# A change to a kernel

A Trainium2 kernel in Tile for eight cores. Each change is traced through the code before it is run; then its result is given, and at the end why.

## The inputs

From the reference program:

~~~python
D_MODEL = 1024
BATCH = 1
SEQ = 256
DEPTH = 2
EXPAND = 2
MIX_W = EXPAND * D_MODEL
A_W = MIX_W // 2
B_W = MIX_W - A_W
POOL_WINDOWS = (2, 4, 8, 16)
POOL_GROUPS = len(POOL_WINDOWS)
POOL_CH = A_W // POOL_GROUPS
CONV_K = 31
IN0_W = A_W + 2 * B_W + MIX_W
HEAD_DIM = 64
N_HEADS = D_MODEL // HEAD_DIM
ATT_W = N_HEADS * HEAD_DIM
IN1_W = 4 * ATT_W
MOBA_BLOCK = 256
MOBA_TOPK = 3
Q_CHUNK = 32
N_EVEN = (DEPTH + 1) // 2
N_ODD = DEPTH // 2
EPS = 1e-6
kernel_name = "hybrid_pool_conformer_moba_block"
_drawn_inputs = setup_float32
def setup_float32(seed: int = 0) -> dict:
    key = jax.random.key(0)
    ks = jax.random.split(key, 20)
    f32 = jnp.float32
    nrm = lambda k, shape, scale: jax.random.normal(k, shape, f32) * scale
    return {
        "x": nrm(ks[0], (BATCH, SEQ, D_MODEL), 1.0),
        "norm0_g": 1.0 + nrm(ks[1], (N_EVEN, D_MODEL), 0.05),
        "w_in0": nrm(ks[2], (N_EVEN, D_MODEL, IN0_W), D_MODEL ** -0.5),
        "pool_w": nrm(ks[3], (N_EVEN, POOL_GROUPS, POOL_CH, POOL_CH), POOL_CH ** -0.5),
        "pool_scale": 1.0 + nrm(ks[4], (N_EVEN, A_W), 0.1),
        "conv_w": nrm(ks[5], (N_EVEN, CONV_K, B_W), CONV_K ** -0.5),
        "conv_b": nrm(ks[6], (N_EVEN, B_W), 0.02),
        "cnorm_g": 1.0 + nrm(ks[7], (N_EVEN, B_W), 0.05),
        "cnorm_b": nrm(ks[8], (N_EVEN, B_W), 0.02),
        "w_out0": nrm(ks[9], (N_EVEN, MIX_W, D_MODEL), 0.5 * MIX_W ** -0.5),
        "norm1_g": 1.0 + nrm(ks[10], (N_ODD, D_MODEL), 0.05),
        "w_in1": nrm(ks[11], (N_ODD, D_MODEL, IN1_W), D_MODEL ** -0.5),
        "q_norm_g": 1.0 + nrm(ks[12], (N_ODD, HEAD_DIM), 0.05),
        "k_norm_g": 1.0 + nrm(ks[13], (N_ODD, HEAD_DIM), 0.05),
        "w_out1": nrm(ks[14], (N_ODD, ATT_W, D_MODEL), 0.5 * ATT_W ** -0.5),
    }
def setup_float32(seed=0):
    import zlib
    import numpy as np
    out = dict(_drawn_inputs(seed))
    spreads = {}
    factors = {'norm0_g': 3.293,
     'pool_scale': 3.115,
     'conv_b': 8.0,
     'cnorm_g': 7.703,
     'cnorm_b': 8.0,
     'norm1_g': 6.1,
     'q_norm_g': 8.0,
     'k_norm_g': 8.0}
    for name, (base, spread) in spreads.items():
        noise = np.random.default_rng([zlib.crc32(name.encode()), seed]).standard_normal(out[name].shape)
        drawn = base * np.exp(spread * noise) if base else spread * noise
        out[name] = __import__('jax').numpy.asarray(drawn.astype(out[name].dtype))
    for name, factor in factors.items():
        out[name] = (out[name] * factor).astype(out[name].dtype)
    return out
def setup_inputs():
    return {k: jnp.asarray(v).astype(jnp.bfloat16) for k, v in setup_float32(0).items()}
~~~

## The kernel

This version passes the check below.

~~~python
import numpy as np
import ml_dtypes
from concourse import mybir
import concourse.bass as bass
F16 = mybir.dt.float16
BF = mybir.dt.bfloat16
F32 = mybir.dt.float32
ALU = mybir.AluOpType
ACT = mybir.ActivationFunctionType
AX = mybir.AxisListType
CORES = ("core_a", "core_b", "hbm")
EPS = 1e-6
SC = 16.0
NEG = -1e30
def input_shard_spec():
    return {
        "pool_w": (None, ("core_a", "core_b"), None, "hbm"),
        "pool_scale": (None, CORES),
        "conv_w": (None, None, CORES),
        "conv_b": (None, CORES),
        "cnorm_g": (None, CORES),
        "cnorm_b": (None, CORES),
        "w_out0": (None, None, CORES),
        "norm1_g": (None, CORES),
        "w_out1": (None, None, CORES),
    }
def _constants():
    bf = ml_dtypes.bfloat16
    pool = np.zeros((4, 256, 256), np.float32)
    for g, w in enumerate((2, 4, 8, 16)):
        for t in range(256):
            lo = max(t + 1 - w, 0)
            pool[g, lo:t + 1, t] += 1.0 / (t + 1 - lo)
            pool[g, t, t] -= 1.0
    slopes = np.exp2(-8.0 * np.arange(1, 17, dtype=np.float32) / 16).astype(np.float32)
    ab = slopes[:, None] * np.arange(256, dtype=np.float32)[None, :]
    hi = ab.astype(bf)
    mid = (ab - hi.astype(np.float32)).astype(bf)
    lo_ = (ab - hi.astype(np.float32) - mid.astype(np.float32)).astype(bf)
    row = np.stack([hi, mid, lo_], 0).reshape(3, 8, 512).transpose(1, 0, 2).copy()
    return pool.astype(np.float16), row
def kernel(tc, ins, outs):
    nc = tc.nc
    out = outs[0]
    pool_np, row_np = _constants()
    pm_d = nc.inline_tensor(pool_np, name="cst_pm")
    row_d = nc.inline_tensor(row_np, name="cst_row")
    V, A, P, G, S = nc.vector, nc.scalar, nc.tensor, nc.gpsimd, nc.sync
    with tc.sbuf_pool(name="sb", bufs=1) as sb, tc.psum_pool(name="ps", bufs=7) as pp, \
            tc.psum_pool(name="pw", bufs=1) as pwp:
        def T(shape, dt, name):
            return sb.tile(shape, dt, name=name)
        def PS(shape, dt=F32):
            return pp.tile(shape, dt, name="psum", tag="psum")
        stall = T([128, 8, 4], F32, "stall")
        s1all = T([128, 8, 2], F32, "s1all")
        ya_all = [T([128, 8, 128], F16, f"ya_all{n}") for n in range(2)]
        yb_all = [T([128, 8, 128], F16, f"yb_all{n}") for n in range(2)]
        h1 = [T([128, 8, 128], F16, f"h1_{n}") for n in range(2)]
        y1all = [T([128, 8, 128], F16, f"y1all{n}") for n in range(2)]
        oall = [T([128, 8, 128], BF, f"oall{n}") for n in range(2)]
        bufs = [stall, s1all] + ya_all + yb_all + h1 + y1all + oall
        with tc.collective(replica_groups=[list(range(8))], shared_outs=[b[:] for b in bufs], sems=len(bufs)) as cc, \
                tc.manual_schedule():
            sems = list(cc.sems)
            def gather(dst, src, spread=False):
                r = sems.pop()
                if spread:
                    inc = cc.remote_dma_broadcast_einops(dst[:], src, remote_sem=r, repeat="R (a k) f -> S (R a) k f", sizes={"k": 8})
                else:
                    inc = cc.remote_dma_broadcast_einops(dst[:], src, remote_sem=r, repeat="R p f -> S p R f")
                cc.wait_inc(r, inc, acquire=[dst[:]])
            hs = [slice(0, 128), slice(128, 256)]
            c1 = [slice(0, 1), slice(1, 2)]
            xt = T([128, 2, 1024], BF, "xt")
            xr = ins["x"][0].rearrange("(n p) d -> p n d", p=128)
            S.dma_start(out=xt[:, :, 0:512], in_=xr[:, :, 0:512])
            pid = S.partition_id()
            rows_a = T([8, 128], BF, "rows_a")
            A.dma_start(out=rows_a[:], in_=ins["norm0_g"][0].rearrange("(k p) -> k p", p=128))
            A.dma_start(out=xt[:, :, 512:1024], in_=xr[:, :, 512:1024])
            rows_b = T([31, 128], BF, "rows_b")
            A.dma_start(out=rows_b[:], in_=ins["conv_w"][0])
            A.preload_act_table_set("silu_and_others")
            wrm = T([128, 256], BF, "wrm")
            V.memset(wrm[:], 0.0)
            pdum = pwp.tile([128, 256], F32, name="pdum")
            def warm(n):
                for _ in range(n):
                    P.matmul(pdum[:], lhsT=wrm[:, 0:128], rhs=wrm[:], start=True, stop=True, skip_group_check=True)
            idf = T([128, 128], F32, "idf")
            G.memset(idf[:], 1.0)
            G.affine_select(out=idf[:], in_=idf[:], pattern=[[-1, 128]], compare_op=ALU.is_equal, fill=0.0, base=0, channel_multiplier=1)
            idb = T([128, 128], BF, "idb")
            V.tensor_copy(idb[:], idf[:])
            zi = T([128, 164], F16, "zi")
            V.memset(zi[:], 0.0)
            idh = zi[:, 30:158]
            V.tensor_copy(idh, idf[:])
            id4 = T([128, 32], BF, "id4")
            for q in range(4):
                sl = slice(q * 32, q * 32 + 32)
                V.tensor_copy(id4[sl, :], idf[sl, sl])
            nhalf = T([128, 2], F32, "nhalf")
            V.memset(nhalf[:], -0.5)
            win = ins["w_in0"][0].rearrange("(k p) (c n) -> p k c n", p=128, c=5)
            wb = T([128, 8, 2, 128], BF, "wb")
            for lo in (0, 4):
                for c in (1, 0):
                    S.dma_start(out=wb[:, lo:lo + 4, c], in_=win[:, lo:lo + 4, 1 + c, bass.ds(pid * 128, 128)])
            wa = T([128, 8, 256], BF, "wa")
            for lo in (0, 4):
                S.dma_start(out=wa[:, lo:lo + 4], in_=win[:, lo:lo + 4, 0, bass.ds((pid // 2) * 256, 256)])
            wz = T([128, 2, 8, 128], BF, "wz")
            for j in (1, 0):
                for lo in (0, 4):
                    S.dma_start(out=wz[:, j, lo:lo + 4], in_=win[:, lo:lo + 4, 3 + j, bass.ds(pid * 128, 128)])
                if j == 1:
                    pw = T([128, 2, 128], BF, "pw")
                    S.dma_start(out=pw[:], in_=ins["pool_w"][0, 0].rearrange("(j p) e -> p j e", p=128))
                    pm = T([128, 2, 256], F16, "pm")
                    S.dma_start(out=pm[:], in_=pm_d[bass.ds(pid // 2, 1)].rearrange("o (j p) t -> p (o j) t", p=128))
            wo0 = T([128, 2, 8, 128], BF, "wo0")
            win1 = ins["w_in1"][0].rearrange("(k p) (c n) -> p k c n", p=128, c=4)
            w1 = T([128, 4, 8, 128], BF, "w1")
            wo1 = T([128, 8, 128], BF, "wo1")
            alr = T([3, 512], BF, "alr")
            def load_wo0(j):
                S.dma_start(out=wo0[:, j], in_=ins["w_out0"][0, j * 1024:(j + 1) * 1024].rearrange("(p k) d -> p k d", k=8))
            def load_w1(c, lo, gate=True):
                if gate:
                    V.memset(w1[0:1, c, lo, 0:1], 0.0)
                S.dma_start(out=w1[:, c, lo:lo + 4], in_=win1[:, lo:lo + 4, c, bass.ds(pid * 128, 128)])
            load_wo0(1)
            load_wo0(0)
            S.dma_start(out=alr[:], in_=row_d[bass.ds(pid, 1)].rearrange("o r k -> r (o k)"))
            rows_c = T([7, 128], BF, "rows_c")
            def small(j):
                if j < 5:
                    G.dma_start(out=rows_c[j:j + 1, :], in_=ins[["conv_b", "cnorm_g", "cnorm_b", "pool_scale", "norm1_g"][j]][:, :])
                else:
                    G.dma_start(out=rows_c[j:j + 1, :].rearrange("o (h d) -> o h d", h=2), in_=ins[["q_norm_g", "k_norm_g"][j - 5]][:, :].unsqueeze(1).to_broadcast([1, 2, 64]))
            for j in range(7):
                small(j)
            warm(11)
            pss = PS([128, 8], BF)
            P.transpose(pss[:], rows_a[:], idb[0:8, 0:8])
            g0 = T([128, 8], F32, "g0")
            V.tensor_scalar(out=g0[:], in0=pss[:], scalar1=1.0 / SC, scalar2=None, op0=ALU.mult)
            ssq = T([128, 2, 2], F32, "ssq")
            junk = T([128, 4, 512], BF, "junk")
            hT = T([128, 8, 256], F16, "hT")
            pst = []
            for d in range(2):
                pst.append(PS([128, 4, 256], BF))
                for k in range(4):
                    for n in range(2):
                        P.transpose(pst[d][:, k, hs[n]], xt[:, n, (d * 4 + k) * 128:(d * 4 + k + 1) * 128], idb[:])
                if d == 0:
                    warm(2)
                    psw = PS([128, 4, 8])
                    for b in range(4):
                        for q in range(4):
                            P.matmul(psw[32 * q:32 * q + 32, b], lhsT=rows_b[:, 32 * b:32 * b + 32], rhs=idb[0:31, q:q + 29:4], start=True, stop=True, skip_group_check=True)
                for n in range(2):
                    A.activation(junk[:, 2 * d + n], xt[:, n, d * 512:(d + 1) * 512], ACT.Square, scale=1.0 / 256, accum_out=ssq[:, d, n:n + 1])
                for k in range(4):
                    kx = d * 4 + k
                    V.tensor_scalar(out=hT[:, kx], in0=pst[d][:, k], scalar1=g0[:, kx:kx + 1], scalar2=None, op0=ALU.mult)
            ms = T([128, 2], F32, "ms")
            V.scalar_tensor_tensor(out=ms[:], in0=ssq[:, 0], scalar=4 * EPS / (SC * SC), in1=ssq[:, 1], op0=ALU.add, op1=ALU.add)
            r0h = T([128, 2], F32, "r0h")
            G.tensor_tensor(out=r0h[:], in0=ms[:], in1=nhalf[:], op=ALU.pow)
            pidg = G.partition_id()
            xc = T([128, 2, 128], BF, "xc")
            G.tensor_copy(xc[:], xt[:, :, bass.ds(pidg * 128, 128)])
            mkq = T([128, 4, 128], BF, "mkq")
            G.memset(mkq[:], 0.0)
            G.affine_select(out=mkq[:, 2:4], in_=mkq[:, 2:4], pattern=[[0, 2], [1, 128]], compare_op=ALU.is_ge, fill=NEG, base=0, channel_multiplier=-1)
            mqk = T([128, 2, 2, 128], BF, "mqk")
            G.memset(mqk[:], 0.0)
            G.affine_select(out=mqk[:, :, 1], in_=mqk[:, :, 1], pattern=[[0, 2], [-1, 128]], compare_op=ALU.is_ge, fill=NEG, base=0, channel_multiplier=1)
            w4 = T([128, 8, 4], BF, "w4")
            V.tensor_copy(w4[:].rearrange("p i b -> p b i"), psw[:])
            dg = T([128, 32, 32], BF, "dg")
            def diag(lo, hi):
                V.tensor_tensor(out=dg[:, lo:hi], in0=id4[:].unsqueeze(1).to_broadcast([128, hi - lo, 32]), in1=w4[:].rearrange("p i b -> p (i b)")[:, lo:hi].unsqueeze(2).to_broadcast([128, hi - lo, 32]), op=ALU.mult)
            pbb = [PS([128, 2, 128]) for n in range(2)]
            for k in range(4):
                for n in range(2):
                    P.matmul(pbb[n][:], lhsT=hT[:, k, hs[n]], rhs=wb[:, k], start=(k == 0), stop=False, skip_group_check=True)
            for c in (1, 0):
                for k in range(4, 8):
                    for n in range(2):
                        P.matmul(pbb[n][:, c], lhsT=hT[:, k, hs[n]], rhs=wb[:, k, c], start=False, stop=(k == 7), skip_group_check=True)
            pu = [PS([128, 284]) for b in range(4)]
            diag(0, 32)
            th = T([128, 2, 128], F32, "th")
            uT = T([128, 2, 128], F16, "uT")
            for n in range(2):
                A.activation(th[:, n], pbb[n][:, 1], ACT.Tanh, scale=r0h[:, c1[n]])
            for n in range(2):
                V.tensor_scalar(out=th[:, n], in0=th[:, n], scalar1=1.0, scalar2=r0h[:, c1[n]], op0=ALU.add, op1=ALU.mult)
                V.tensor_tensor(out=uT[:, n], in0=pbb[n][:, 0], in1=th[:, n], op=ALU.mult)
            psa = []
            def aproj(j, lo, hi):
                if lo == 0:
                    psa.append(PS([128, 256]))
                for k in range(lo, hi):
                    P.matmul(psa[j][:], lhsT=wa[:, k, j * 128:(j + 1) * 128], rhs=hT[:, k], start=(k == 0), stop=(k == 7))
            warm(3)
            u4 = T([128, 4, 284], F16, "u4")
            for b in range(4):
                for n in range(2):
                    for q in range(4):
                        sl = slice(q, 158) if n == 0 else slice(30, 156 + q)
                        lo = 0 if n == 0 else 158 - q
                        P.matmul(pu[b][32 * q:32 * q + 32, lo:lo + sl.stop - sl.start], lhsT=uT[:, n, 32 * b:32 * b + 32], rhs=zi[:, sl], start=True, stop=True, skip_group_check=True)
                if b % 2 == 0:
                    V.tensor_copy(u4[:, b], pu[b][:, 0:284])
                else:
                    A.copy(u4[:, b], pu[b][:, 0:284])
            psr = PS([128, 256])
            for n in range(2):
                P.matmul(psr[:, hs[n]], lhsT=r0h[:, c1[n]].to_broadcast([128, 128]), rhs=idf[:], start=True, stop=True)
            rb = T([128, 256], F32, "rb")
            psv = PS([128, 7], BF)
            P.transpose(psv[:], rows_c[:], idb[0:7, 0:7])
            vec = T([128, 7], F32, "vec")
            V.tensor_copy(vec[:], psv[:])
            aproj(0, 0, 4)
            pc = [PS([128, 128]) for n in range(2)]
            for n in range(2):
                for i in range(8):
                    for b in range(4):
                        P.matmul(pc[n][32 * b:32 * b + 32, :], lhsT=dg[:, 4 * i + b], rhs=u4[:, b, 4 * i + n * 128:4 * i + n * 128 + 128], start=(i == 0), stop=(i == 7), skip_group_check=True)
            c16 = T([128, 2, 128], F16, "c16")
            V.tensor_scalar(out=c16[:, 0], in0=pc[0][:], scalar1=vec[:, 0:1], scalar2=None, op0=ALU.add)
            A.activation(c16[:, 1], pc[1][:], ACT.Identity, bias=vec[:, 0:1])
            pcT = [PS([128, 128], F16) for n in range(2)]
            st = T([128, 2, 2], F32, "st")
            cj = T([128, 2, 128], BF, "cj")
            for n in range(2):
                P.transpose(pcT[n][:], c16[:, n], idh)
            aproj(0, 4, 8)
            for n in range(2):
                A.activation(cj[:, n], pcT[n][:], ACT.Square, accum_out=st[:, 1, c1[n]])
            for n in (1, 0):
                V.tensor_reduce(out=st[:, 0, c1[n]], in_=pcT[n][:], axis=AX.X, op=ALU.add)
            gather(stall, st[:].rearrange("p a b -> p (a b)"))
            V.tensor_scalar(out=rb[:], in0=psr[:], scalar1=2.0, scalar2=None, op0=ALU.mult)
            cng, cnb, psc, g1, qkg = (T([128, 1], F32, nm) for nm in ("cng", "cnb", "psc", "g1", "qkg"))
            V.tensor_scalar(out=cng[:], in0=vec[:, 1:2], scalar1=32.0, scalar2=None, op0=ALU.mult)
            V.tensor_copy(cnb[:], vec[:, 2:3])
            V.tensor_scalar(out=psc[:], in0=vec[:, 3:4], scalar1=2.0 / SC, scalar2=None, op0=ALU.mult)
            V.tensor_copy(g1[:], vec[:, 4:5])
            V.scalar_tensor_tensor(out=qkg[:], in0=vec[:, 5:6], scalar=0.125, in1=vec[:, 6:7], op0=ALU.mult, op1=ALU.mult)
            load_w1(0, 0)
            load_w1(0, 4)
            load_w1(1, 0)
            z = T([128, 2, 256], F32, "z")
            sz = T([128, 2, 256], F32, "sz")
            tot = T([128, 2, 2], F32, "tot")
            qv = T([128, 1, 2], F32, "qv")
            vv = T([128, 2], F32, "vv")
            mean = T([128, 2], F32, "mean")
            rs = T([128, 2], F32, "rs")
            ln = T([128, 2, 128], F16, "ln")
            yb = T([128, 2, 128], F32, "yb")
            y = T([128, 2, 256], F16, "y")
            a16 = T([128, 2, 256], F16, "a16")
            psz = {}
            def zproj(j):
                psz[j] = PS([128, 256])
                for k in range(8):
                    P.matmul(psz[j][:], lhsT=wz[:, j, k], rhs=hT[:, k], start=(k == 0), stop=(k == 7))
            def zact(j):
                V.tensor_tensor(out=z[:, j], in0=psz[j][:], in1=rb[:], op=ALU.mult)
                A.activation(sz[:, j], z[:, j], ACT.Silu)
            zproj(1)
            zact(1)
            A.copy(a16[:, 0], psa[0][:])
            V.tensor_reduce(out=tot[:].rearrange("p a b -> p (a b)"), in_=stall[:].rearrange("p r f -> p f r"), axis=AX.X, op=ALU.add)
            V.scalar_tensor_tensor(out=qv[:, 0], in0=tot[:, 0], scalar=-1.0 / 1024, in1=tot[:, 0], op0=ALU.mult, op1=ALU.mult)
            V.tensor_scalar(out=mean[:], in0=tot[:, 0], scalar1=1.0 / 1024, scalar2=None, op0=ALU.mult)
            V.tensor_tensor(out=vv[:], in0=qv[:, 0], in1=tot[:, 1], op=ALU.add)
            V.tensor_scalar(out=vv[:], in0=vv[:], scalar1=0.0, scalar2=1024 * EPS, op0=ALU.max, op1=ALU.add)
            G.tensor_tensor(out=rs[:], in0=vv[:], in1=nhalf[:], op=ALU.pow)
            aproj(1, 0, 8)
            A.copy(a16[:, 1], psa[1][:])
            zproj(0)
            zact(0)
            b16 = T([128, 2, 128], F16, "b16")
            psb = []
            for n in range(2):
                psb.append(PS([128, 128]))
                for j in range(2):
                    P.matmul(psb[n][:], lhsT=a16[:, j, hs[n]], rhs=pw[:, j], start=(j == 0), stop=(j == 1))
            for n in range(2):
                V.tensor_scalar(out=ln[:, n], in0=pcT[n][:], scalar1=mean[:, c1[n]], scalar2=rs[:, c1[n]], op0=ALU.subtract, op1=ALU.mult)
                pt = PS([128, 128], F16)
                P.transpose(pt[:], ln[:, n], idh)
                A.activation(yb[:, n], pt[:], ACT.Silu, scale=cng[:], bias=cnb[:])
            for n in range(2):
                V.scalar_tensor_tensor(out=y[:, 1, hs[n]], in0=yb[:, n], scalar=1.0 / SC, in1=sz[:, 1, hs[n]], op0=ALU.mult, op1=ALU.mult)
                gather(yb_all[n], y[:, 1, hs[n]], True)
            for n in range(2):
                V.tensor_scalar(out=b16[:, n], in0=psb[n][:], scalar1=r0h[:, c1[n]], scalar2=None, op0=ALU.mult)
            load_w1(1, 4)
            A.preload_act_table_set("natural_log_exp_and_others")
            psy = PS([128, 256])
            for n in range(2):
                P.matmul(psy[:], lhsT=b16[:, n], rhs=pm[:, n], start=(n == 0), stop=(n == 1))
            for n in range(2):
                V.scalar_tensor_tensor(out=y[:, 0, hs[n]], in0=psy[:, hs[n]], scalar=psc[:], in1=sz[:, 0, hs[n]], op0=ALU.mult, op1=ALU.mult)
                gather(ya_all[n], y[:, 0, hs[n]], True)
            load_w1(3, 0)
            load_w1(3, 4)
            idb16 = T([128, 128], BF, "idb16")
            V.tensor_scalar(out=idb16[:], in0=idf[:], scalar1=1.0 / SC, scalar2=None, op0=ALU.mult)
            onesf = T([128, 1], F32, "onesf")
            V.memset(onesf[:], 1.0)
            ones3 = T([3, 128], BF, "ones3")
            V.memset(ones3[:], 1.0)
            v16 = T([128, 2, 2, 65], F16, "v16")
            V.memset(v16[:, :, :, 64:65], 1.0)
            qT = T([128, 2, 2, 128], F16, "qT")
            V.memset(qT[:], 0.0)
            c40 = T([128, 2], F32, "c40")
            V.memset(c40[:, 0:1], 40.0)
            V.memset(c40[:, 1:2], -float(np.log(SC)))
            x1 = T([128, 256], F32, "x1")
            x1sq = T([128, 256], F32, "x1sq")
            h1c = T([128, 256], F16, "h1c")
            s1 = T([128, 2], F32, "s1")
            ps1 = []
            warm(4)
            for n in range(2):
                p = PS([128, 128])
                ps1.append(p)
                P.matmul(p[:], lhsT=xc[:, n], rhs=idb16[:], start=True, stop=False, skip_group_check=True)
                for k in range(8):
                    P.matmul(p[:], lhsT=wo0[:, 1, k], rhs=yb_all[n][:, k], start=False, stop=False, skip_group_check=True)
            warm(2)
            for n in range(2):
                p = ps1[n]
                for k in range(8):
                    P.matmul(p[:], lhsT=wo0[:, 0, k], rhs=ya_all[n][:, k], start=False, stop=(k == 7), skip_group_check=True)
                V.tensor_scalar(out=h1c[:, hs[n]], in0=p[:], scalar1=g1[:], scalar2=None, op0=ALU.mult)
                A.activation(x1sq[:, hs[n]], p[:], ACT.Square)
                gather(h1[n], h1c[:, hs[n]])
            ps2 = PS([128, 2])
            for n in range(2):
                P.matmul(ps2[:, c1[n]], lhsT=x1sq[:, hs[n]], rhs=onesf[:], start=True, stop=True)
            V.tensor_copy(s1[:], ps2[:])
            gather(s1all, s1[:])
            for c, lo in ((2, 0), (2, 4)):
                load_w1(c, lo)
            V.memset(wo1[0:1, 0, 0:1], 0.0)
            S.dma_start(out=wo1[:], in_=ins["w_out1"][0].rearrange("(p k) d -> p k d", k=8))
            for n in range(2):
                V.tensor_copy(x1[:, hs[n]], ps1[n][:])
            warm(12)
            t1 = T([128, 2], F32, "t1")
            et1 = T([128, 2], F32, "et1")
            lt = T([128, 2], F32, "lt")
            r1 = T([128, 2], F32, "r1")
            qsq = T([128, 2, 256], F32, "qsq")
            qm = T([128, 2, 4], F32, "qm")
            qr = T([128, 2, 4], F32, "qr")
            qk16 = T([128, 2, 2, 128], F16, "qk16")
            ex = T([128, 2, 128], F32, "ex")
            sz1 = T([128, 2, 128], F32, "sz1")
            kT = T([128, 256], F16, "kT")
            nm = T([128, 2, 2], BF, "nm")
            rl = T([128, 2, 2], F32, "rl")
            y1 = T([128, 2, 128], F16, "y1")
            y1T = T([128, 2, 128], F16, "y1T")
            o16 = T([128, 2, 128], BF, "o16")
            pT = [T([128, n + 1, 2, 128], F16, f"pT{n}") for n in range(2)]
            pq, pz, pv, pt, pS, pe, po, pf = ({} for _ in range(8))
            def row1():
                V.tensor_reduce(out=t1[:], in_=s1all[:].rearrange("p r f -> p f r"), axis=AX.X, op=ALU.add)
                V.tensor_scalar(out=t1[:], in0=t1[:], scalar1=1.0 / 1024, scalar2=EPS / (SC * SC), op0=ALU.mult, op1=ALU.add)
                V.tensor_scalar(out=et1[:], in0=t1[:], scalar1=EPS, scalar2=None, op0=ALU.mult)
                A.activation(lt[:], t1[:], ACT.Ln)
                A.activation(r1[:], lt[:], ACT.Exp, scale=-0.5)
            def qkproj(n):
                pq[n] = PS([128, 2, 128])
                for k in range(8):
                    P.matmul(pq[n][:], lhsT=h1[n][:, k], rhs=w1[:, 0:2, k], start=(k == 0), stop=(k == 7))
            def proj1(n, d, c):
                d[n] = PS([128, 128])
                for k in range(8):
                    P.matmul(d[n][:], lhsT=h1[n][:, k], rhs=w1[:, c, k], start=(k == 0), stop=(k == 7))
            def n_sq(n):
                A.activation(qsq[:, n], pq[n][:].rearrange("p a b -> p (a b)"), ACT.Square)
            def n_red(n):
                V.tensor_reduce(out=qm[:, n], in_=qsq[:, n].rearrange("p (a d) -> p a d", d=64), axis=AX.X, op=ALU.add)
            def n_ln(n):
                A.activation(qm[:, n], qm[:, n], ACT.Ln, scale=1.0 / 64, bias=et1[:, c1[n]])
            def n_exp(n):
                A.activation(qr[:, n], qm[:, n], ACT.Exp, scale=-0.5)
            def n_mul(n):
                V.tensor_tensor(
                    out=qk16[:, n].rearrange("p c (h d) -> p (c h) d", d=64),
                    in0=pq[n][:].rearrange("p c (h d) -> p (c h) d", d=64),
                    in1=qr[:, n].unsqueeze(2).to_broadcast([128, 4, 64]), op=ALU.mult)
            def qktr_pe(n):
                pt[n] = PS([128, 2, 128], F16)
                for a in range(2):
                    P.transpose(pt[n][:, a], qk16[:, n, a], idh)
            def qktr_ev(n):
                A.copy(kT[:, hs[n]], pt[n][:, 1])
                for h in range(2):
                    sl = slice(h * 64, h * 64 + 64)
                    V.tensor_scalar(out=qT[sl, n, h], in0=pt[n][sl, 0], scalar1=qkg[sl], scalar2=None, op0=ALU.mult)
            def s_pre(n):
                w = 128 * (n + 1)
                pS[n] = PS([128, 2, w])
                P.matmul(pS[n][:], lhsT=idb[:], rhs=mqk[:, :, 1 - n:2].rearrange("p h a b -> p h (a b)"), start=True, stop=False, skip_group_check=True)
                P.matmul(pS[n][:], lhsT=ones3[:], rhs=alr[:].rearrange("r (h k) -> r h k", h=2)[:, :, 0:w], start=False, stop=False, skip_group_check=True)
            def s_mm(n):
                for h in range(2):
                    P.matmul(pS[n][:, h], lhsT=qT[:, n, h], rhs=kT[:, 0:128 * (n + 1)], start=False, stop=(h == 1), skip_group_check=True)
            def s_max(n):
                V.tensor_reduce(out=nm[:, n], in_=pS[n][:], axis=AX.X, op=ALU.max, negate=True)
            def e_pre(n):
                pe[n] = PS([128, n + 1, 2, 128])
                P.matmul(pe[n][:].rearrange("p j h q -> p (j h) q"), lhsT=idb[:], rhs=mkq[:, 2 - 2 * n:4], start=True, stop=False, skip_group_check=True)
                for j in range(n + 1):
                    for h in range(2):
                        P.matmul(pe[n][:, j, h], lhsT=alr[:, h * 256 + j * 128:h * 256 + (j + 1) * 128], rhs=ones3[:], start=False, stop=False, skip_group_check=True)
            def e_mm(n):
                for j in range(n + 1):
                    P.matmul(pe[n][:, j], lhsT=kT[:, hs[j]], rhs=qT[:, n], start=False, stop=False, skip_group_check=True)
            def e_max(n):
                for j in range(n + 1):
                    for h in range(2):
                        P.matmul(pe[n][:, j, h], lhsT=nm[:, n, h:h + 1].to_broadcast([128, 128]), rhs=idb[:], start=False, stop=True, skip_group_check=True)
                A.activation(pT[n][:], pe[n][:], ACT.Exp)
            def vcopy(n):
                A.activation(v16[:, n, :, 0:64], pv[n][:].rearrange("p (h d) -> p h d", d=64), ACT.Copy, scale=r1[:, c1[n]])
            def zrelu(n):
                A.activation(ex[:, n], pz[n][:], ACT.Relu, scale=r1[:, c1[n]], bias=c40[:, 0:1])
            def zsig():
                A.activation(ex[:], ex[:], ACT.Exp, scale=-1.0, bias=c40[:, 0:1])
                A.activation(ex[:], ex[:], ACT.Ln, bias=1.0)
                A.activation(ex[:], ex[:], ACT.Exp, scale=-1.0, bias=c40[:, 1:2])
            def zmul(n):
                V.scalar_tensor_tensor(out=sz1[:, n], in0=pz[n][:], scalar=r1[:, c1[n]], in1=ex[:, n], op0=ALU.mult, op1=ALU.mult)
            def pvmm(n):
                po[n] = PS([128, 2, 65])
                for h in range(2):
                    for j in range(n + 1):
                        P.matmul(po[n][:, h], lhsT=pT[n][:, j, h], rhs=v16[:, j, h], start=(j == 0), stop=(j == n))
            def y1out(n):
                V.reciprocal(rl[:, n].unsqueeze(2), po[n][:, :, 64:65])
                for h in range(2):
                    V.scalar_tensor_tensor(out=y1[:, n, h * 64:(h + 1) * 64], in0=po[n][:, h, 0:64], scalar=rl[:, n, h:h + 1], in1=sz1[:, n, h * 64:(h + 1) * 64], op0=ALU.mult, op1=ALU.mult)
            def y1send(n):
                py = PS([128, 128], F16)
                P.transpose(py[:], y1[:, n], idh)
                V.tensor_copy(y1T[:, n], py[:])
                gather(y1all[n], y1T[:, n], True)
            def out_pre(n):
                pf[n] = PS([128, 128])
                P.matmul(pf[n][:], lhsT=x1[:, hs[n]], rhs=idf[:], start=True, stop=False)
            def outproj(n):
                for k in range(8):
                    P.matmul(pf[n][:], lhsT=y1all[n][:, k], rhs=wo1[:, k], start=False, stop=(k == 7))
                V.tensor_scalar(out=o16[:, n], in0=pf[n][:], scalar1=SC, scalar2=None, op0=ALU.mult)
                gather(oall[n], o16[:, n])
                S.dma_start(out=out[0, n * 128:(n + 1) * 128, :], in_=oall[n][:].rearrange("p r c -> p (r c)"))
            row1()
            qkproj(0)
            n_sq(0)
            n_red(0)
            qkproj(1)
            n_ln(0)
            n_sq(1)
            n_exp(0)
            n_red(1)
            n_mul(0)
            proj1(0, pz, 3)
            s_pre(0)
            e_pre(0)
            qktr_pe(0)
            proj1(1, pz, 3)
            n_ln(1)
            n_exp(1)
            n_mul(1)
            qktr_ev(0)
            qktr_pe(1)
            s_pre(1)
            s_mm(0)
            qktr_ev(1)
            e_mm(0)
            s_max(0)
            s_mm(1)
            zrelu(0)
            zrelu(1)
            s_max(1)
            e_max(0)
            proj1(0, pv, 2)
            vcopy(0)
            e_pre(1)
            e_mm(1)
            zsig()
            zmul(0)
            pvmm(0)
            y1out(0)
            e_max(1)
            proj1(1, pv, 2)
            vcopy(1)
            y1send(0)
            zmul(1)
            out_pre(0)
            out_pre(1)
            pvmm(1)
            y1out(1)
            y1send(1)
            warm(2)
            outproj(0)
            outproj(1)
~~~

## The check

Each version is built for the chip and then run in the instruction-level simulator with its race detector on. The run must end, and the outputs must be finite and agree with the reference within bounds. A version can fail by a data race, a semaphore race, a deadlock, NaN or inf, wrong values, a read of memory that it has not written, or a refusal by the build. The simulator fills memory that was never written with NaN and refuses most reads of bytes that still belong to an earlier tile. Tile gives a tile its slot at its first write; tiles of one tag take their slots in the order in which the code first writes them, while other ready work may be reordered; a deadlock over slots is found when the kernel is built.

## Change 1, to the kernel above

~~~diff
--- before.py
+++ after.py
@@ -103,6 +103,10 @@
                 V.tensor_copy(id4[sl, :], idf[sl, sl])
             nhalf = T([128, 2], F32, "nhalf")
             V.memset(nhalf[:], -0.5)
+            onesf = T([128, 1], F32, "onesf")
+            V.memset(onesf[:], 1.0)
+            ones3 = T([3, 128], BF, "ones3")
+            V.memset(ones3[:], 1.0)
             win = ins["w_in0"][0].rearrange("(k p) (c n) -> p k c n", p=128, c=5)
             wb = T([128, 8, 2, 128], BF, "wb")
             for lo in (0, 4):
@@ -134,14 +138,14 @@
             load_wo0(1)
             load_wo0(0)
             S.dma_start(out=alr[:], in_=row_d[bass.ds(pid, 1)].rearrange("o r k -> r (o k)"))
-            rows_c = T([7, 128], BF, "rows_c")
-            def small(j):
-                if j < 5:
-                    G.dma_start(out=rows_c[j:j + 1, :], in_=ins[["conv_b", "cnorm_g", "cnorm_b", "pool_scale", "norm1_g"][j]][:, :])
-                else:
-                    G.dma_start(out=rows_c[j:j + 1, :].rearrange("o (h d) -> o h d", h=2), in_=ins[["q_norm_g", "k_norm_g"][j - 5]][:, :].unsqueeze(1).to_broadcast([1, 2, 64]))
-            for j in range(7):
-                small(j)
+            load_w1(0, 0, False)
+            rows_d = T([1, 128], BF, "rows_d")
+            G.dma_start(out=rows_d[:], in_=ins["conv_b"][:, :])
+            rows_c = T([6, 128], BF, "rows_c")
+            for j, nm_ in enumerate(["cnorm_g", "cnorm_b", "pool_scale", "norm1_g"]):
+                G.dma_start(out=rows_c[j:j + 1, :], in_=ins[nm_][:, :])
+            for j, nm_ in enumerate(["q_norm_g", "k_norm_g"]):
+                G.dma_start(out=rows_c[4 + j:5 + j, :].rearrange("o (h d) -> o h d", h=2), in_=ins[nm_][:, :].unsqueeze(1).to_broadcast([1, 2, 64]))
             warm(11)
             pss = PS([128, 8], BF)
             P.transpose(pss[:], rows_a[:], idb[0:8, 0:8])
@@ -151,24 +155,28 @@
             junk = T([128, 4, 512], BF, "junk")
             hT = T([128, 8, 256], F16, "hT")
             pst = []
+            psw = None
+            def evict(k):
+                V.tensor_scalar(out=hT[:, k], in0=pst[k // 2][:, k % 2], scalar1=g0[:, k:k + 1], scalar2=None, op0=ALU.mult)
             for d in range(2):
-                pst.append(PS([128, 4, 256], BF))
-                for k in range(4):
+                for k in range(4 * d, 4 * d + 4):
+                    if k % 2 == 0:
+                        pst.append(PS([128, 2, 256], BF))
                     for n in range(2):
-                        P.transpose(pst[d][:, k, hs[n]], xt[:, n, (d * 4 + k) * 128:(d * 4 + k + 1) * 128], idb[:])
+                        P.transpose(pst[k // 2][:, k % 2, hs[n]], xt[:, n, k * 128:(k + 1) * 128], idb[:])
                 if d == 0:
-                    warm(2)
-                    psw = PS([128, 4, 8])
+                    psw = PS([128, 33])
                     for b in range(4):
                         for q in range(4):
-                            P.matmul(psw[32 * q:32 * q + 32, b], lhsT=rows_b[:, 32 * b:32 * b + 32], rhs=idb[0:31, q:q + 29:4], start=True, stop=True, skip_group_check=True)
+                            P.matmul(psw[32 * q:32 * q + 32, 8 * b:8 * b + 8], lhsT=rows_b[:, 32 * b:32 * b + 32], rhs=idb[0:31, q:q + 29:4], start=True, stop=True, skip_group_check=True)
                 for n in range(2):
                     A.activation(junk[:, 2 * d + n], xt[:, n, d * 512:(d + 1) * 512], ACT.Square, scale=1.0 / 256, accum_out=ssq[:, d, n:n + 1])
-                for k in range(4):
-                    kx = d * 4 + k
-                    V.tensor_scalar(out=hT[:, kx], in0=pst[d][:, k], scalar1=g0[:, kx:kx + 1], scalar2=None, op0=ALU.mult)
+            for k in range(6):
+                evict(k)
             ms = T([128, 2], F32, "ms")
             V.scalar_tensor_tensor(out=ms[:], in0=ssq[:, 0], scalar=4 * EPS / (SC * SC), in1=ssq[:, 1], op0=ALU.add, op1=ALU.add)
+            evict(6)
+            evict(7)
             r0h = T([128, 2], F32, "r0h")
             G.tensor_tensor(out=r0h[:], in0=ms[:], in1=nhalf[:], op=ALU.pow)
             pidg = G.partition_id()
@@ -181,7 +189,9 @@
             G.memset(mqk[:], 0.0)
             G.affine_select(out=mqk[:, :, 1], in_=mqk[:, :, 1], pattern=[[0, 2], [-1, 128]], compare_op=ALU.is_ge, fill=NEG, base=0, channel_multiplier=1)
             w4 = T([128, 8, 4], BF, "w4")
-            V.tensor_copy(w4[:].rearrange("p i b -> p b i"), psw[:])
+            cbias = T([128, 1], F32, "cbias")
+            V.tensor_copy(w4[:].rearrange("p i b -> p b i"), psw[:, 0:32].rearrange("p (b i) -> p b i", b=4))
+            V.tensor_copy(cbias[:], psw[:, 32:33])
             dg = T([128, 32, 32], BF, "dg")
             def diag(lo, hi):
                 V.tensor_tensor(out=dg[:, lo:hi], in0=id4[:].unsqueeze(1).to_broadcast([128, hi - lo, 32]), in1=w4[:].rearrange("p i b -> p (i b)")[:, lo:hi].unsqueeze(2).to_broadcast([128, hi - lo, 32]), op=ALU.mult)
@@ -189,6 +199,7 @@
             for k in range(4):
                 for n in range(2):
                     P.matmul(pbb[n][:], lhsT=hT[:, k, hs[n]], rhs=wb[:, k], start=(k == 0), stop=False, skip_group_check=True)
+            P.matmul(psw[:, 32:33], lhsT=rows_d[:], rhs=ones3[0:1, 0:1], start=True, stop=True, skip_group_check=True)
             for c in (1, 0):
                 for k in range(4, 8):
                     for n in range(2):
@@ -197,67 +208,70 @@
             diag(0, 32)
             th = T([128, 2, 128], F32, "th")
             uT = T([128, 2, 128], F16, "uT")
+            zir = T([128, 2, 164], F16, "zir")
             for n in range(2):
                 A.activation(th[:, n], pbb[n][:, 1], ACT.Tanh, scale=r0h[:, c1[n]])
-            for n in range(2):
-                V.tensor_scalar(out=th[:, n], in0=th[:, n], scalar1=1.0, scalar2=r0h[:, c1[n]], op0=ALU.add, op1=ALU.mult)
-                V.tensor_tensor(out=uT[:, n], in0=pbb[n][:, 0], in1=th[:, n], op=ALU.mult)
+                V.tensor_scalar(out=zir[:, n], in0=zi[:], scalar1=r0h[:, c1[n]], scalar2=None, op0=ALU.mult)
+            for n in range(2):
+                V.scalar_tensor_tensor(out=uT[:, n], in0=th[:, n], scalar=1.0, in1=pbb[n][:, 0], op0=ALU.add, op1=ALU.mult)
             psa = []
             def aproj(j, lo, hi):
                 if lo == 0:
                     psa.append(PS([128, 256]))
                 for k in range(lo, hi):
                     P.matmul(psa[j][:], lhsT=wa[:, k, j * 128:(j + 1) * 128], rhs=hT[:, k], start=(k == 0), stop=(k == 7))
-            warm(3)
+            aproj(0, 0, 4)
+            warm(1)
             u4 = T([128, 4, 284], F16, "u4")
             for b in range(4):
                 for n in range(2):
                     for q in range(4):
                         sl = slice(q, 158) if n == 0 else slice(30, 156 + q)
                         lo = 0 if n == 0 else 158 - q
-                        P.matmul(pu[b][32 * q:32 * q + 32, lo:lo + sl.stop - sl.start], lhsT=uT[:, n, 32 * b:32 * b + 32], rhs=zi[:, sl], start=True, stop=True, skip_group_check=True)
+                        P.matmul(pu[b][32 * q:32 * q + 32, lo:lo + sl.stop - sl.start], lhsT=uT[:, n, 32 * b:32 * b + 32], rhs=zir[:, n, sl], start=True, stop=True, skip_group_check=True)
                 if b % 2 == 0:
                     V.tensor_copy(u4[:, b], pu[b][:, 0:284])
                 else:
                     A.copy(u4[:, b], pu[b][:, 0:284])
-            psr = PS([128, 256])
-            for n in range(2):
-                P.matmul(psr[:, hs[n]], lhsT=r0h[:, c1[n]].to_broadcast([128, 128]), rhs=idf[:], start=True, stop=True)
-            rb = T([128, 256], F32, "rb")
-            psv = PS([128, 7], BF)
-            P.transpose(psv[:], rows_c[:], idb[0:7, 0:7])
-            vec = T([128, 7], F32, "vec")
-            V.tensor_copy(vec[:], psv[:])
-            aproj(0, 0, 4)
+            aproj(0, 4, 8)
             pc = [PS([128, 128]) for n in range(2)]
             for n in range(2):
                 for i in range(8):
                     for b in range(4):
                         P.matmul(pc[n][32 * b:32 * b + 32, :], lhsT=dg[:, 4 * i + b], rhs=u4[:, b, 4 * i + n * 128:4 * i + n * 128 + 128], start=(i == 0), stop=(i == 7), skip_group_check=True)
             c16 = T([128, 2, 128], F16, "c16")
-            V.tensor_scalar(out=c16[:, 0], in0=pc[0][:], scalar1=vec[:, 0:1], scalar2=None, op0=ALU.add)
-            A.activation(c16[:, 1], pc[1][:], ACT.Identity, bias=vec[:, 0:1])
+            V.tensor_scalar(out=c16[:, 0], in0=pc[0][:], scalar1=cbias[:], scalar2=None, op0=ALU.add)
+            A.activation(c16[:, 1], pc[1][:], ACT.Identity, bias=cbias[:])
+            idb16 = T([128, 128], BF, "idb16")
+            V.tensor_scalar(out=idb16[:], in0=idf[:], scalar1=1.0 / SC, scalar2=None, op0=ALU.mult)
             pcT = [PS([128, 128], F16) for n in range(2)]
             st = T([128, 2, 2], F32, "st")
             cj = T([128, 2, 128], BF, "cj")
             for n in range(2):
                 P.transpose(pcT[n][:], c16[:, n], idh)
-            aproj(0, 4, 8)
-            for n in range(2):
-                A.activation(cj[:, n], pcT[n][:], ACT.Square, accum_out=st[:, 1, c1[n]])
-            for n in (1, 0):
-                V.tensor_reduce(out=st[:, 0, c1[n]], in_=pcT[n][:], axis=AX.X, op=ALU.add)
+            A.activation(cj[:, 0], pcT[0][:], ACT.Square, accum_out=st[:, 1, 0:1])
+            V.tensor_reduce(out=st[:, 0, 1:2], in_=pcT[1][:], axis=AX.X, op=ALU.add)
+            V.tensor_reduce(out=st[:, 0, 0:1], in_=pcT[0][:], axis=AX.X, op=ALU.add)
+            A.activation(cj[:, 1], pcT[1][:], ACT.Square, accum_out=st[:, 1, 1:2])
             gather(stall, st[:].rearrange("p a b -> p (a b)"))
+            load_w1(0, 4)
+            load_w1(1, 0)
+            load_w1(1, 4)
+            psr = PS([128, 256])
+            for n in range(2):
+                P.matmul(psr[:, hs[n]], lhsT=r0h[:, c1[n]].to_broadcast([128, 128]), rhs=idf[:], start=True, stop=True)
+            rb = T([128, 256], F32, "rb")
+            psv = PS([128, 6], BF)
+            P.transpose(psv[:], rows_c[:], idb[0:6, 0:6])
+            vec = T([128, 6], F32, "vec")
+            V.tensor_copy(vec[:], psv[:])
             V.tensor_scalar(out=rb[:], in0=psr[:], scalar1=2.0, scalar2=None, op0=ALU.mult)
             cng, cnb, psc, g1, qkg = (T([128, 1], F32, nm) for nm in ("cng", "cnb", "psc", "g1", "qkg"))
-            V.tensor_scalar(out=cng[:], in0=vec[:, 1:2], scalar1=32.0, scalar2=None, op0=ALU.mult)
-            V.tensor_copy(cnb[:], vec[:, 2:3])
-            V.tensor_scalar(out=psc[:], in0=vec[:, 3:4], scalar1=2.0 / SC, scalar2=None, op0=ALU.mult)
-            V.tensor_copy(g1[:], vec[:, 4:5])
-            V.scalar_tensor_tensor(out=qkg[:], in0=vec[:, 5:6], scalar=0.125, in1=vec[:, 6:7], op0=ALU.mult, op1=ALU.mult)
-            load_w1(0, 0)
-            load_w1(0, 4)
-            load_w1(1, 0)
+            V.tensor_scalar(out=cng[:], in0=vec[:, 0:1], scalar1=32.0, scalar2=None, op0=ALU.mult)
+            V.tensor_copy(cnb[:], vec[:, 1:2])
+            V.tensor_scalar(out=psc[:], in0=vec[:, 2:3], scalar1=2.0 / SC, scalar2=None, op0=ALU.mult)
+            V.tensor_copy(g1[:], vec[:, 3:4])
+            V.scalar_tensor_tensor(out=qkg[:], in0=vec[:, 4:5], scalar=0.125, in1=vec[:, 5:6], op0=ALU.mult, op1=ALU.mult)
             z = T([128, 2, 256], F32, "z")
             sz = T([128, 2, 256], F32, "sz")
             tot = T([128, 2, 2], F32, "tot")
@@ -288,12 +302,10 @@
             G.tensor_tensor(out=rs[:], in0=vv[:], in1=nhalf[:], op=ALU.pow)
             aproj(1, 0, 8)
             A.copy(a16[:, 1], psa[1][:])
+            b16 = T([128, 2, 128], F16, "b16")
+            psb = [PS([128, 128]) for n in range(2)]
             zproj(0)
-            zact(0)
-            b16 = T([128, 2, 128], F16, "b16")
-            psb = []
-            for n in range(2):
-                psb.append(PS([128, 128]))
+            for n in range(2):
                 for j in range(2):
                     P.matmul(psb[n][:], lhsT=a16[:, j, hs[n]], rhs=pw[:, j], start=(j == 0), stop=(j == 1))
             for n in range(2):
@@ -301,12 +313,14 @@
                 pt = PS([128, 128], F16)
                 P.transpose(pt[:], ln[:, n], idh)
                 A.activation(yb[:, n], pt[:], ACT.Silu, scale=cng[:], bias=cnb[:])
-            for n in range(2):
-                V.scalar_tensor_tensor(out=y[:, 1, hs[n]], in0=yb[:, n], scalar=1.0 / SC, in1=sz[:, 1, hs[n]], op0=ALU.mult, op1=ALU.mult)
-                gather(yb_all[n], y[:, 1, hs[n]], True)
-            for n in range(2):
-                V.tensor_scalar(out=b16[:, n], in0=psb[n][:], scalar1=r0h[:, c1[n]], scalar2=None, op0=ALU.mult)
-            load_w1(1, 4)
+            V.tensor_tensor(out=z[:, 0], in0=psz[0][:], in1=rb[:], op=ALU.mult)
+            V.tensor_scalar(out=b16[:, 0], in0=psb[0][:], scalar1=r0h[:, c1[0]], scalar2=None, op0=ALU.mult)
+            V.scalar_tensor_tensor(out=y[:, 1, hs[0]], in0=yb[:, 0], scalar=1.0 / SC, in1=sz[:, 1, hs[0]], op0=ALU.mult, op1=ALU.mult)
+            gather(yb_all[0], y[:, 1, hs[0]], True)
+            A.activation(sz[:, 0], z[:, 0], ACT.Silu)
+            V.tensor_scalar(out=b16[:, 1], in0=psb[1][:], scalar1=r0h[:, c1[1]], scalar2=None, op0=ALU.mult)
+            V.scalar_tensor_tensor(out=y[:, 1, hs[1]], in0=yb[:, 1], scalar=1.0 / SC, in1=sz[:, 1, hs[1]], op0=ALU.mult, op1=ALU.mult)
+            gather(yb_all[1], y[:, 1, hs[1]], True)
             A.preload_act_table_set("natural_log_exp_and_others")
             psy = PS([128, 256])
             for n in range(2):
@@ -316,12 +330,6 @@
                 gather(ya_all[n], y[:, 0, hs[n]], True)
             load_w1(3, 0)
             load_w1(3, 4)
-            idb16 = T([128, 128], BF, "idb16")
-            V.tensor_scalar(out=idb16[:], in0=idf[:], scalar1=1.0 / SC, scalar2=None, op0=ALU.mult)
-            onesf = T([128, 1], F32, "onesf")
-            V.memset(onesf[:], 1.0)
-            ones3 = T([3, 128], BF, "ones3")
-            V.memset(ones3[:], 1.0)
             v16 = T([128, 2, 2, 65], F16, "v16")
             V.memset(v16[:, :, :, 64:65], 1.0)
             qT = T([128, 2, 2, 128], F16, "qT")
@@ -349,6 +357,7 @@
                 V.tensor_scalar(out=h1c[:, hs[n]], in0=p[:], scalar1=g1[:], scalar2=None, op0=ALU.mult)
                 A.activation(x1sq[:, hs[n]], p[:], ACT.Square)
                 gather(h1[n], h1c[:, hs[n]])
+                V.tensor_copy(x1[:, hs[n]], ps1[n][:])
             ps2 = PS([128, 2])
             for n in range(2):
                 P.matmul(ps2[:, c1[n]], lhsT=x1sq[:, hs[n]], rhs=onesf[:], start=True, stop=True)
@@ -358,9 +367,6 @@
                 load_w1(c, lo)
             V.memset(wo1[0:1, 0, 0:1], 0.0)
             S.dma_start(out=wo1[:], in_=ins["w_out1"][0].rearrange("(p k) d -> p k d", k=8))
-            for n in range(2):
-                V.tensor_copy(x1[:, hs[n]], ps1[n][:])
-            warm(12)
             t1 = T([128, 2], F32, "t1")
             et1 = T([128, 2], F32, "et1")
             lt = T([128, 2], F32, "lt")
@@ -378,6 +384,7 @@
             y1T = T([128, 2, 128], F16, "y1T")
             o16 = T([128, 2, 128], BF, "o16")
             pT = [T([128, n + 1, 2, 128], F16, f"pT{n}") for n in range(2)]
+            pvt, ptt = [], []
             pq, pz, pv, pt, pS, pe, po, pf = ({} for _ in range(8))
             def row1():
                 V.tensor_reduce(out=t1[:], in_=s1all[:].rearrange("p r f -> p f r"), axis=AX.X, op=ALU.add)
@@ -390,9 +397,14 @@
                 for k in range(8):
                     P.matmul(pq[n][:], lhsT=h1[n][:, k], rhs=w1[:, 0:2, k], start=(k == 0), stop=(k == 7))
             def proj1(n, d, c):
-                d[n] = PS([128, 128])
+                if d is pz:
+                    d[n] = pdum[:, hs[n]]
+                else:
+                    if n == 0:
+                        pvt.append(PS([128, 2, 128]))
+                    d[n] = pvt[0][:, n]
                 for k in range(8):
-                    P.matmul(d[n][:], lhsT=h1[n][:, k], rhs=w1[:, c, k], start=(k == 0), stop=(k == 7))
+                    P.matmul(d[n], lhsT=h1[n][:, k], rhs=w1[:, c, k], start=(k == 0), stop=(k == 7), skip_group_check=True)
             def n_sq(n):
                 A.activation(qsq[:, n], pq[n][:].rearrange("p a b -> p (a b)"), ACT.Square)
             def n_red(n):
@@ -407,11 +419,14 @@
                     in0=pq[n][:].rearrange("p c (h d) -> p (c h) d", d=64),
                     in1=qr[:, n].unsqueeze(2).to_broadcast([128, 4, 64]), op=ALU.mult)
             def qktr_pe(n):
-                pt[n] = PS([128, 2, 128], F16)
+                if n == 0:
+                    ptt.append(PS([128, 2, 2, 128], F16))
+                pt[n] = ptt[0][:, n]
                 for a in range(2):
                     P.transpose(pt[n][:, a], qk16[:, n, a], idh)
-            def qktr_ev(n):
+            def qktr_kev(n):
                 A.copy(kT[:, hs[n]], pt[n][:, 1])
+            def qktr_qev(n):
                 for h in range(2):
                     sl = slice(h * 64, h * 64 + 64)
                     V.tensor_scalar(out=qT[sl, n, h], in0=pt[n][sl, 0], scalar1=qkg[sl], scalar2=None, op0=ALU.mult)
@@ -440,15 +455,17 @@
                         P.matmul(pe[n][:, j, h], lhsT=nm[:, n, h:h + 1].to_broadcast([128, 128]), rhs=idb[:], start=False, stop=True, skip_group_check=True)
                 A.activation(pT[n][:], pe[n][:], ACT.Exp)
             def vcopy(n):
-                A.activation(v16[:, n, :, 0:64], pv[n][:].rearrange("p (h d) -> p h d", d=64), ACT.Copy, scale=r1[:, c1[n]])
+                A.activation(v16[:, n, :, 0:64], pv[n].rearrange("p (h d) -> p h d", d=64), ACT.Copy, scale=r1[:, c1[n]])
             def zrelu(n):
-                A.activation(ex[:, n], pz[n][:], ACT.Relu, scale=r1[:, c1[n]], bias=c40[:, 0:1])
-            def zsig():
+                A.activation(ex[:, n], pz[n], ACT.Relu, scale=r1[:, c1[n]], bias=c40[:, 0:1])
+            def zsig1():
                 A.activation(ex[:], ex[:], ACT.Exp, scale=-1.0, bias=c40[:, 0:1])
+            def zsig2():
                 A.activation(ex[:], ex[:], ACT.Ln, bias=1.0)
+            def zsig3():
                 A.activation(ex[:], ex[:], ACT.Exp, scale=-1.0, bias=c40[:, 1:2])
             def zmul(n):
-                V.scalar_tensor_tensor(out=sz1[:, n], in0=pz[n][:], scalar=r1[:, c1[n]], in1=ex[:, n], op0=ALU.mult, op1=ALU.mult)
+                V.scalar_tensor_tensor(out=sz1[:, n], in0=pz[n], scalar=r1[:, c1[n]], in1=ex[:, n], op0=ALU.mult, op1=ALU.mult)
             def pvmm(n):
                 po[n] = PS([128, 2, 65])
                 for h in range(2):
@@ -472,6 +489,10 @@
                 V.tensor_scalar(out=o16[:, n], in0=pf[n][:], scalar1=SC, scalar2=None, op0=ALU.mult)
                 gather(oall[n], o16[:, n])
                 S.dma_start(out=out[0, n * 128:(n + 1) * 128, :], in_=oall[n][:].rearrange("p r c -> p (r c)"))
+            s_pre(0)
+            s_pre(1)
+            e_pre(0)
+            e_pre(1)
             row1()
             qkproj(0)
             n_sq(0)
@@ -483,36 +504,36 @@
             n_red(1)
             n_mul(0)
             proj1(0, pz, 3)
-            s_pre(0)
-            e_pre(0)
+            zrelu(0)
+            proj1(1, pz, 3)
             qktr_pe(0)
-            proj1(1, pz, 3)
             n_ln(1)
+            qktr_kev(0)
             n_exp(1)
             n_mul(1)
-            qktr_ev(0)
+            proj1(0, pv, 2)
             qktr_pe(1)
-            s_pre(1)
+            zrelu(1)
+            qktr_qev(0)
+            qktr_kev(1)
             s_mm(0)
-            qktr_ev(1)
+            qktr_qev(1)
             e_mm(0)
             s_max(0)
             s_mm(1)
-            zrelu(0)
-            zrelu(1)
+            e_mm(1)
+            proj1(1, pv, 2)
+            zsig1()
+            zsig2()
             s_max(1)
             e_max(0)
-            proj1(0, pv, 2)
             vcopy(0)
-            e_pre(1)
-            e_mm(1)
-            zsig()
+            zsig3()
+            pvmm(0)
             zmul(0)
-            pvmm(0)
             y1out(0)
+            vcopy(1)
             e_max(1)
-            proj1(1, pv, 2)
-            vcopy(1)
             y1send(0)
             zmul(1)
             out_pre(0)
@@ -520,6 +541,5 @@
             pvmm(1)
             y1out(1)
             y1send(1)
-            warm(2)
             outproj(0)
             outproj(1)
~~~

### Trace

1. Hunks in order.
- H1: `onesf`, `ones3` are created early by V memsets.
- H2: `load_w1(0, 0, False)` is issued early on S. `conv_b` moves to `rows_d` [1,128]; `rows_c` shrinks to six rows.
- H3: `pst` becomes four tiles [128,2,256] BF. `psw` becomes [128,33] with tap columns 0:32. `evict` is ordered around `ms`, and a `warm(2)` goes.
- H4: `cbias` is new, copied from `psw[:, 32:33]`; `w4` comes from `psw[:, 0:32]`.
- H5: a P matmul writes `psw[:, 32:33]`, placed after the first four k of `pbb`.
- H6: `zir` carries `r0h`; `uT` loses it. `aproj(0)` moves, `psr`/`psv` move after the stats gather, vec indices drop by one, and weight loads move.
- H7: `psb`, `zproj(0)`, `z`, `sz`, `b16` are reordered around the two `yb_all` gathers.
- H8: `idb16`, `onesf`, `ones3` leave the late place; `x1` copies move up; `warm(12)` goes.
- H9: `pz` lives in `pdum`; `pv` shares `pvt`; `pt` shares `ptt`. The evictions split, `zsig` becomes three parts, the phase order changes, and a last `warm(2)` goes.

2. H1 and H2. `V.memset(ones3[:], 1.0)` precedes every use, including `rhs=ones3[0:1, 0:1]`. `load_w1(0, 0, False)` drops only `V.memset(w1[0:1, c, lo, 0:1], 0.0)`, which paces the DMA. `w1` has no earlier user and its DMA writes the whole slice. `rows_c` rows 0..3 come from four vectors and rows 4 and 5 from the q/k gains, each repeated twice over 64. All six rows are written before `P.transpose(psv[:], rows_c[:], idb[0:6, 0:6])`. These close.

3. H3, indices. k=0: `pst[0][:, 0]`; k=3: `pst[1][:, 1]`; k=7: `pst[3][:, 1]`. `evict(k)` reads `pst[k // 2][:, k % 2]`, the same place. A tile takes 2·256·2 = 1024 bytes, within one bank. First writes in the `psum` tag are `pss`, `pst0`, `pst1`, `psw`, `pst2`, `pst3`: six tiles for seven slots, so `psw` is the fourth tile and gets a slot that no earlier tile has used. It holds 33·4 = 132 bytes per partition.

4. H3, the `psw` contents. The loop writes `psw[32 * q:32 * q + 32, 8 * b:8 * b + 8]`. For b=0 the columns are 0..7, for b=1 8..15, for b=3 24..31; q=0..3 covers all 128 partitions. Columns 0..31 are therefore full and column 32 is untouched. `w4` reads `psw[:, 0:32]` as (b i), which matches the column numbering 8b+i. `w4` closes.

5. H4 and H5: who writes column 32 before it is read? The read is `V.tensor_copy(cbias[:], psw[:, 32:33])`, placed straight after the `w4` copy. The only writer in the kernel is `P.matmul(psw[:, 32:33], lhsT=rows_d[:], rhs=ones3[0:1, 0:1], start=True, stop=True, ...)`. That line stands later in the code, after the loop `for k in range(4): for n in range(2)` of `pbb`.

6. Can the later matmul still supply the value? Dependencies are taken from accesses in traced order, so the copy comes first and the matmul is ordered after it as a write after a read. No line makes the copy wait for the matmul. The region is under `tc.manual_schedule()`, and swapping the two would break that recorded dependency anyway.

7. Could another matmul have filled column 32 as a side effect? The tap matmuls address only eight columns each. By the Trainium skill's PSUM page, a `start` matmul clears written-bits over the bank but leaves data outside its output alone. The slot is fresh by step 3, so column 32 has never been written: all 128 partitions read by the copy are unwritten bytes. This is a fault on every core and every schedule. The matmul's own operands are sound: K=1, output [128,1] in one bank, `rows_d` written by DMA.

8. Downstream, `cbias` feeds `c16[:, 0]` through `scalar1=cbias[:]` and `c16[:, 1]` through `bias=cbias[:]`. From there it reaches `pcT`, `st` and the gather into `stall`. With NaN fill, any value passed on would be NaN, later than the read itself.

9. H6, scaling. `zi[:, 30:158]` is the identity, so `zir[:, n]` is the identity with row t times `r0h[t, n]`. The matmul contracts tokens, giving `uT[t]·r0h[t]`, the old product. `ssq` is about 1024/65536 = 1/64, so `r0h` is about 8; F16 holds it and the unscaled `uT`. The vec slots match the new row order: 0 cng, 1 cnb, 2 psc, 3 g1, 4 and 5 for `qkg`. These close.

10. H6, banks and gathers. `psr` and `psv` are read by `rb` and `vec` before `zact(1)` and `cng` need them. `sems.pop()` still runs in the order `stall`, `yb_all` 0 and 1, `ya_all`, `h1`, `s1all`, `y1all`, `oall`. That is 10 gathers besides `stall` and `s1all` and 12 in all, matching `len(bufs)` = 2+2+2+2+2+2. No semaphore changes its number of waits.

11. H7. Around `pt`, the psum tiles are `pcT0`, `pcT1`, `psz0`, `psb0`, `psb1` and two `pt`, never all seven live at once: each `pt` is written after the `ln` that reads its `pcT`. Each is freed by a read that needs no later tile: `ln`, `yb`, `z`, `b16`. `sz[:, 0]` is written by the Silu before the `ya` products, and the Silu still precedes the table preload. Closes.

12. H9, slots. `pS0`, `pS1`, `pe0`, `pe1`, `pq0`, `pq1` and `ptt` occupy seven. `pvt` first needs one at `proj1(0, pv, 2)`; `n_mul(0)` and `n_mul(1)`, earlier in the code, free both `pq` slots. Slots come from a free pool, so this does not wait on `s_max(0)`. `po[0]` can take the other `pq` slot or one freed by `pS`. No cycle is found.

13. H9, shared banks. `pz[0]` is complete when `pz[1]` starts in `pdum`; clearing written-bits keeps the data. `zrelu(0)` against `proj1(1, pz, 3)` touches one bank, but Tile serializes a same-bank pair of two engines within a tensor. The same covers `ptt` and `pvt`. `zsig1` follows both `zrelu` calls, and `zmul` follows `zsig3`. Closes.

14. Weighing. The only fault found is the copy into `cbias` ahead of its matmul, and it is certain on every schedule. It is met early, before the convolution. NaN spreading into `c16` would be its consequence, so the forecast is a read of never-written PSUM, with NaN as the nearest alternative label.

Verdict before the run: it reads memory that it has not written, or goes out of bounds (chance of passing: 2 in 100).

### Result

The version read memory that it had not written, or went out of bounds.

~~~text
concourse.bass_interp.WorkerFailure: Worker process crashed during simulation: 1 (exit code 1), 2 (exit code 1), 3 (exit code 1), 4 (exit code 1), 5 (exit code 1), 6 (exit code 1), 7 (exit code 1), 8 (exit code 1)
Worker 1 raised RuntimeError: Attempt to read data for psum tensor psum_214 (id: 5) accessed memory that's uninitialized
(The other workers' errors are in this exception's `raised`, and on stderr.)
~~~

## Trying a fix

Steps 5 to 7 already found it: psum_214 is most likely psw, whose column 32 `V.tensor_copy(cbias[:], psw[:, 32:33])` reads before the `rows_d` matmul writes it. All eight workers crashed; only worker 1's message is printed. Moving the copy behind that matmul keeps the matmul's chosen place.

~~~diff
--- before.py
+++ after.py
@@ -192,5 +192,4 @@
             cbias = T([128, 1], F32, "cbias")
             V.tensor_copy(w4[:].rearrange("p i b -> p b i"), psw[:, 0:32].rearrange("p (b i) -> p b i", b=4))
-            V.tensor_copy(cbias[:], psw[:, 32:33])
             dg = T([128, 32, 32], BF, "dg")
             def diag(lo, hi):
@@ -201,4 +200,5 @@
                     P.matmul(pbb[n][:], lhsT=hT[:, k, hs[n]], rhs=wb[:, k], start=(k == 0), stop=False, skip_group_check=True)
             P.matmul(psw[:, 32:33], lhsT=rows_d[:], rhs=ones3[0:1, 0:1], start=True, stop=True, skip_group_check=True)
+            V.tensor_copy(cbias[:], psw[:, 32:33])
             for c in (1, 0):
                 for k in range(4, 8):
~~~

The copy now depends on the matmul that fills column 32 on all 128 partitions, and still precedes both `c16` writes. psw stays live longer: with psw, pbb0, pbb1, psa0 and three pu tiles all seven slots are used, and pu3 takes one freed by the copy or by uT, both earlier, so no cycle appears. The rest is the risk: later phases never ran, above all the shared `pdum`, `pvt` and `ptt` banks. Chance of passing: 84 in 100.

The patched version passed the check.

The run confirms that the unwritten read is gone and that no second failure stood behind it; the patched version was not run on a chip. The patch cures the fault. `diag(0, 32)` now stands behind a Vector copy that waits for the `rows_d` matmul. The copy could also stand later, anywhere before `c16`.

## Why change 1 failed

The deciding rule is that a read must follow its writer in the code: Tile derives dependencies from the accesses in the order the code makes them, so a later matmul is only a write after a read. Before the change, the bias came from `vec`, copied out of `psv` after the transpose that filled it.

A chip would be harmed: the copy would take whatever the bank held, and by the Trainium skill's PSUM page data persists from earlier kernels, so `c16` would get a wrong bias (not run).

The trace in hindsight. Steps 5 to 7 decided it, and they hold.

Step 9 has one slip: each `ssq` entry sums 512 columns and is about 1/128; it is `ms`, the sum of the two halves, that is about 1/64, so `r0h` is still about 8.

The first result names only `psum_214`; the pass of the patched version, which moves nothing but the copy into `cbias`, settles that the unwritten bytes were column 32 of `psw`. The slot and shared-bank reasoning in steps 11 to 13 is supported by the pass of the patched version, in the simulator only.

To carry over. When a change adds a column to a shared PSUM tile and reads it beside older columns, check that the new column's own writer stands before that read in the code, since Tile orders accesses only as the code makes them.
